# S5 mixer: scratch and power tables moved to PSUM, new bank plan, new GLU split and hand-written issue order

A Trainium2 kernel in Tile, reviewed for correctness before it was run.

## The reference

~~~python
import math
import jax, jax.numpy as jnp
from jax import lax
import numpy as np
D_MODEL = 1024
BATCH = 1
SEQ = 512
DEPTH = 2
N_MIXERS = 2
SSM_GROUP = 16
SSM_GROUPS = D_MODEL // SSM_GROUP
SSM_STATE = 64
DT_MIN = 1e-3
DT_MAX = 1e-1
SSM_C_STD = 0.5
SB_HEADS = 16
SB_HEAD_DIM = D_MODEL // SB_HEADS
Q_BLOCK = 128
FFN_HIDDEN = -(-8 * D_MODEL // (3 * 256)) * 256
DEEPNORM_ALPHA = (2 * DEPTH) ** 0.25
DEEPNORM_BETA = (8 * DEPTH) ** -0.25
LN_EPS = 1e-5
N_SSM_LAYERS = (DEPTH + 1) // 2
N_SB_LAYERS = DEPTH // 2
kernel_name = "interleaved_s5_stickbreaking_deepnorm"
def layer_norm(x, g, b):
    xf = x.astype(jnp.float32)
    mu = jnp.mean(xf, axis=-1, keepdims=True)
    var = jnp.mean(jnp.square(xf - mu), axis=-1, keepdims=True)
    y = (xf - mu) * lax.rsqrt(var + LN_EPS) * g.astype(jnp.float32) + b.astype(jnp.float32)
    return y.astype(x.dtype)
def _cmul(ar, ai, br, bi):
    return ar * br - ai * bi, ar * bi + ai * br
def _ssm_combine(left, right):
    alr, ali, blr, bli = left
    arr, ari, brr, bri = right
    ar, ai = _cmul(arr, ari, alr, ali)
    br, bi = _cmul(arr, ari, blr, bli)
    return ar, ai, br + brr, bi + bri
def s5_mixer(x, a_re, a_im, log_dt, b_re, b_im, c_re, c_im, d_skip, w_glu, w_out):
    bsz, seq, _ = x.shape
    f32 = jnp.float32
    u = x.astype(f32).reshape(bsz, seq, SSM_GROUPS, SSM_GROUP)
    dt = jnp.exp(log_dt.astype(f32))[:, None]
    lam_re = jnp.minimum(a_re.astype(f32), -1e-4)
    lam_im = a_im.astype(f32)
    mag = jnp.exp(lam_re * dt)
    lbar_re = mag * jnp.cos(lam_im * dt)
    lbar_im = mag * jnp.sin(lam_im * dt)
    den = lam_re * lam_re + lam_im * lam_im
    num_re = lbar_re - 1.0
    num_im = lbar_im
    coef_re = (num_re * lam_re + num_im * lam_im) / den
    coef_im = (num_im * lam_re - num_re * lam_im) / den
    bb_re, bb_im = _cmul(coef_re[..., None], coef_im[..., None],
                         b_re.astype(f32), b_im.astype(f32))
    bu_re = jnp.einsum('blgh,gph->lbgp', u, bb_re)
    bu_im = jnp.einsum('blgh,gph->lbgp', u, bb_im)
    a_seq_re = jnp.broadcast_to(lbar_re, (seq, 1, SSM_GROUPS, SSM_STATE))
    a_seq_im = jnp.broadcast_to(lbar_im, (seq, 1, SSM_GROUPS, SSM_STATE))
    _, _, s_re, s_im = lax.associative_scan(
        _ssm_combine, (a_seq_re, a_seq_im, bu_re, bu_im), axis=0)
    y = (jnp.einsum('lbgp,ghp->blgh', s_re, c_re.astype(f32))
         - jnp.einsum('lbgp,ghp->blgh', s_im, c_im.astype(f32)))
    y = y.reshape(bsz, seq, D_MODEL) + d_skip.astype(f32) * x.astype(f32)
    h = jax.nn.gelu(y).astype(x.dtype)
    val, gate = jnp.split(h @ w_glu, 2, axis=-1)
    z = val * jax.nn.sigmoid(gate)
    return (z @ w_out).astype(x.dtype)
def stick_breaking_mixer(x, w_qkv, w_o):
    bsz, seq, _ = x.shape
    f32 = jnp.float32
    q, k, v = jnp.split(x @ w_qkv, 3, axis=-1)
    to_heads = lambda t: t.reshape(bsz, seq, SB_HEADS, SB_HEAD_DIM).transpose(0, 2, 1, 3)
    q, k, v = to_heads(q), to_heads(k), to_heads(v)
    scale = SB_HEAD_DIM ** -0.5
    outs = []
    for blk in range(seq // Q_BLOCK):
        q0 = blk * Q_BLOCK
        kv_len = q0 + Q_BLOCK
        qb = q[:, :, q0:kv_len].astype(f32)
        kb = k[:, :, :kv_len].astype(f32)
        vb = v[:, :, :kv_len]
        z = jnp.einsum('bhqd,bhkd->bhqk', qb, kb) * scale
        t_idx = q0 + jnp.arange(Q_BLOCK)[:, None]
        s_idx = jnp.arange(kv_len)[None, :]
        past = s_idx < t_idx
        log_beta = jax.nn.log_sigmoid(z)
        log_1m_beta = jnp.where(past, jax.nn.log_sigmoid(-z), 0.0)
        between = lax.cumsum(log_1m_beta, axis=3, reverse=True) - log_1m_beta
        weights = jnp.where(past, jnp.exp(log_beta + between), 0.0)
        outs.append(jnp.einsum('bhqk,bhkd->bhqd', weights.astype(vb.dtype), vb))
    o = jnp.concatenate(outs, axis=2)
    o = o.transpose(0, 2, 1, 3).reshape(bsz, seq, D_MODEL)
    return (o @ w_o).astype(x.dtype)
def swiglu_ffn(x, w_gu, w_down):
    g, u = jnp.split(x @ w_gu, 2, axis=-1)
    return (jax.nn.silu(g) * u) @ w_down
def setup_inputs(seed: int = 0) -> dict:
    key = jax.random.key(seed)
    ks = jax.random.split(key, 24)
    f32 = jnp.float32
    nrm = lambda k, shape, std: jax.random.normal(k, shape, f32) * std
    G, P, H, D, F = SSM_GROUPS, SSM_STATE, SSM_GROUP, D_MODEL, FFN_HIDDEN
    x = jax.random.normal(ks[0], (BATCH, SEQ, D), f32)
    ssm_a_re = -0.5 + nrm(ks[1], (N_SSM_LAYERS, G, P), 0.01)
    ssm_a_im = (math.pi * jnp.arange(P, dtype=f32))[None, None, :] + nrm(ks[2], (N_SSM_LAYERS, G, P), 0.01)
    ssm_log_dt = jax.random.uniform(ks[3], (N_SSM_LAYERS, G), f32,
                                    minval=math.log(DT_MIN), maxval=math.log(DT_MAX))
    ssm_b_re = nrm(ks[4], (N_SSM_LAYERS, G, P, H), (2 * H) ** -0.5)
    ssm_b_im = nrm(ks[5], (N_SSM_LAYERS, G, P, H), (2 * H) ** -0.5)
    ssm_c_re = nrm(ks[6], (N_SSM_LAYERS, G, H, P), SSM_C_STD)
    ssm_c_im = nrm(ks[7], (N_SSM_LAYERS, G, H, P), SSM_C_STD)
    ssm_d = nrm(ks[8], (N_SSM_LAYERS, D), 1.0)
    ssm_w_glu = nrm(ks[9], (N_SSM_LAYERS, D, 2 * D), D ** -0.5)
    ssm_w_out = nrm(ks[10], (N_SSM_LAYERS, D, D), D ** -0.5 * DEEPNORM_BETA)
    sb_w_qkv = nrm(ks[11], (N_SB_LAYERS, D, 3 * D), D ** -0.5)
    sb_w_o = nrm(ks[12], (N_SB_LAYERS, D, D), D ** -0.5 * DEEPNORM_BETA)
    ffn_w_gu = nrm(ks[13], (DEPTH, D, 2 * F), D ** -0.5)
    ffn_w_down = nrm(ks[14], (DEPTH, F, D), F ** -0.5 * DEEPNORM_BETA)
    ln_mix_g = 1.0 + nrm(ks[15], (DEPTH, D), 0.02)
    ln_mix_b = nrm(ks[16], (DEPTH, D), 0.02)
    ln_ffn_g = 1.0 + nrm(ks[17], (DEPTH, D), 0.02)
    ln_ffn_b = nrm(ks[18], (DEPTH, D), 0.02)
    return {"x": x,
            "ssm_a_re": ssm_a_re, "ssm_a_im": ssm_a_im, "ssm_log_dt": ssm_log_dt,
            "ssm_b_re": ssm_b_re, "ssm_b_im": ssm_b_im,
            "ssm_c_re": ssm_c_re, "ssm_c_im": ssm_c_im, "ssm_d": ssm_d,
            "ssm_w_glu": ssm_w_glu, "ssm_w_out": ssm_w_out,
            "sb_w_qkv": sb_w_qkv, "sb_w_o": sb_w_o,
            "ffn_w_gu": ffn_w_gu, "ffn_w_down": ffn_w_down,
            "ln_mix_g": ln_mix_g, "ln_mix_b": ln_mix_b,
            "ln_ffn_g": ln_ffn_g, "ln_ffn_b": ln_ffn_b}
def reference(x, ssm_a_re, ssm_a_im, ssm_log_dt, ssm_b_re, ssm_b_im, ssm_c_re, ssm_c_im,
              ssm_d, ssm_w_glu, ssm_w_out, sb_w_qkv, sb_w_o, ffn_w_gu, ffn_w_down,
              ln_mix_g, ln_mix_b, ln_ffn_g, ln_ffn_b):
    h = x
    for i in range(DEPTH):
        j = i // N_MIXERS
        if i % N_MIXERS == 0:
            mix = s5_mixer(h, ssm_a_re[j], ssm_a_im[j], ssm_log_dt[j], ssm_b_re[j], ssm_b_im[j],
                           ssm_c_re[j], ssm_c_im[j], ssm_d[j], ssm_w_glu[j], ssm_w_out[j])
        else:
            mix = stick_breaking_mixer(h, sb_w_qkv[j], sb_w_o[j])
        h = layer_norm(DEEPNORM_ALPHA * h + mix, ln_mix_g[i], ln_mix_b[i])
        h = layer_norm(DEEPNORM_ALPHA * h + swiglu_ffn(h, ffn_w_gu[i], ffn_w_down[i]),
                       ln_ffn_g[i], ln_ffn_b[i])
    return h
_drawn_inputs = setup_inputs
def setup_inputs(seed=0):
    import zlib
    import numpy as np
    out = dict(_drawn_inputs(seed))
    spreads = {}
    factors = {'ssm_a_re': 200.0,
     'ssm_a_im': 27.792,
     'ssm_log_dt': 29.248,
     'ssm_b_re': 38.304,
     'ssm_b_im': 38.104,
     'ssm_c_re': 38.016,
     'ssm_c_im': 38.208}
    for name, (base, spread) in spreads.items():
        noise = np.random.default_rng([zlib.crc32(name.encode()), seed]).standard_normal(out[name].shape)
        drawn = base * np.exp(spread * noise) if base else spread * noise
        out[name] = __import__('jax').numpy.asarray(drawn.astype(out[name].dtype))
    for name, factor in factors.items():
        out[name] = (out[name] * factor).astype(out[name].dtype)
    return out
~~~

## The kernel before

This version passed the check below.

Parts that the change does not touch are left out, as marked.

~~~python
from contextlib import ExitStack
import numpy as np
import concourse.bass as bass
import concourse.tile as tile
from concourse import mybir
from concourse.masks import make_identity
F32 = mybir.dt.float32
F32R = mybir.dt.float32r
I32 = mybir.dt.int32
AF = mybir.ActivationFunctionType
ALU = mybir.AluOpType
PSUM = bass.MemoryType.PSUM
DRAM = bass.MemoryType.DRAM
S = 512
D = 1024
KD = D // 128
F = 2816
KF = F // 128
L = 8
NCH = S // L
NBLK = 4
GB = 8
ALPHA = 4.0 ** 0.25
EPS = 1e-5
MAGIC = 12582912.0
# ... lines 26 to 28 left out
EXP_C = [0.5000000047890585, 0.16666666788260256, 0.04166634948672058,
         0.00833328299952925, 0.0013941390965014097, 0.00019907927025168405]
TWO_PI = [6.28125, 0.001934051513671875, 1.255422830581665e-06, 2.430840251310684e-10]
SIN_C = [-0.16666666616669903, 0.008333330968149696, -0.00019840860340756522,
         2.75252239787796e-06, -2.388836207101544e-08]
COS_C = [-0.4999999999987624, 0.04166666663072917, -0.001388888719057367,
         2.4801293451850785e-05, -2.753430371190801e-07, 2.004312773824119e-09]
MUL, ADD, SUB = ALU.mult, ALU.add, ALU.subtract
def glu_items(text):
    first = [(int(w[0]), [int(q) for q in w[1:]]) for w in text.split()]
    keep = [i for i, _ in first[-2:]]
    left = lambda i: [q for q in range(4) if not any(i == t and q in qs for t, qs in first)]
    order = keep + [i for i, _ in first[:-2] if i not in keep]
    order = list(dict.fromkeys(order))
    order += [i for i in range(8) if i not in order]
    return first, [(i, left(i)) for i in order]
GLU_FIRST, GLU_LAST = glu_items(
    "30 50 10 40 60 51 41 11 201 312 0012 70 612")
SSM_ORDER = (
    "e0 g0 j0 h0 t0 i0 T0 M0 m0 B0 k0 r0 g1 j1 b0 s0 t1 h1 i1 p e1 g2 T1 d2 n0 M1 y0 z0 e2 l0 k1 j2 m1 p "
    "r1 s1 t2 u1 n1 u1 T2 u1 p g3 e3 m2 h2 u1 M2 y1 i2 t3 p z1 u1 k2 l1 u1 j3 n2 r2 p u1 u1 u1 s2 h3 i3 "
    "y2 T3 z2 p l2 p k3 p M3 n3 m3 r3 s3 u1 u1 p p p y3 p w0 p p z3 l3 w2 p p"
)
TNX = {0: 0, 1: 1, 2: 0}
RING = 37
NRES = 8
TLAG, ALAG = 2, 5
SIDE_PACE = 2.24
def rsqrt(nc, tmp, var):
    V = nc.vector
    mk = lambda n, t=F32: tmp.tile([128, 1], t, tag=f"rq_{n}", name=f"rq_{n}", bufs=2)
# ... lines 60 to 97 left out
def sincos_precise(nc, tmp, th, sn, cs):
# ... lines 99 to 116 left out
    for ca, cb in zip(SIN_C[-2::-1] + [None], COS_C[-2::-1]):
        if ca is not None:
            V.scalar_tensor_tensor(out=a, in0=a, scalar=ca, in1=z, op0=ALU.add, op1=ALU.mult)
            yield
# ... lines 121 to 130 left out
ATT_MAIN = [("qk", 0), ("qk", 1), ("v", 0), ("qk", 2), ("qk", 3), ("v", 1), ("qk", 4), ("qk", 5), ("v", 2),
            ("qk", 6), ("qk", 7), ("v", 3)]
class Ring:
    def __init__(self, pool, n):
        self.pool, self.free, self.n = pool, list(range(n)), 0
        self.slot = {}
    def get(self, name, dtype=F32R):
        i = self.free.pop(0)
        self.n += 1
        t = self.pool.tile([128, 1024], dtype, tag=f"s{i}", bufs=1, name=f"{name}_{self.n}")
        self.slot[t.name] = i
        return t
    def put(self, *ts):
        for t in ts:
            self.free.append(self.slot.pop(t.name))
# ... lines 146 to 158 left out
class Weights:
# ... lines 160 to 165 left out
    def add(self, ap):
        self.src.append(ap)
        return len(self.src) - 1
    def load(self, upto):
        while self.loaded <= min(upto, len(self.src) - 1):
            t = self.ring.get("raw", F32)
            self.nc.sync.dma_start(out=t, in_=self.src[self.loaded])
            self.raw[self.loaded] = t
            self.loaded += 1
    def pump(self, upto):
        nc = self.nc
        upto = min(upto, len(self.src) - 1)
# ... lines 178 to 196 left out
class Trunk:
    def __init__(self, tc, io, ctx):
        self.tc, self.nc, self.io = tc, tc.nc, io
        nc, E = tc.nc, ctx.enter_context
        self.const = E(tc.tile_pool(name="const", bufs=1))
        self.tmp = E(tc.tile_pool(name="tmp", bufs=2))
        self.ring = Ring(E(tc.tile_pool(name="ring", bufs=1)), RING)
        self.ps = E(tc.tile_pool(name="ps", bufs=1, space=PSUM)).tile([128, 8, 512], F32, name="psum")
        self.ident = self.const.tile([128, 128], F32, name="ident")
        make_identity(nc, self.ident)
        self.xres = self.const.tile([128, 4, D], F32, name="xres")
        self.xh = self.const.tile([128, KD, S], F32R, name="xh")
        self.xl = self.const.tile([128, KD, S], F32R, name="xl")
        self.w0 = self.const.tile([128, 768], F32R, name="w0")
# ... lines 211 to 229 left out
    def add_ffn(self, l):
        ws, io = self.ws, self.io
        self.c_gu[l] = [[ws.add(io["w_gu"][l, i, v]) for v in range(2)] for i in range(KF)]
        self.c_dn[l] = [ws.add(io["w_down"][l, k]) for k in range(KF)]
    def split(self, h, l, src):
        self.nc.scalar.activation(h, src, AF.Copy)
        self.nc.vector.tensor_tensor(out=l, in0=src, in1=h.bitcast(F32), op=SUB)
    def mm3(self, out, sh, sl, mh, ml, first, last):
        mm = self.nc.tensor.matmul
        mm(out=out, lhsT=sh, rhs=mh, start=first, stop=False)
        mm(out=out, lhsT=sl, rhs=mh, start=False, stop=False)
        mm(out=out, lhsT=sh, rhs=ml, start=False, stop=last)
    def fm(self, out, hl, cols=slice(0, S)):
        wh = hl[0].rearrange("p (k m) -> p k m", k=KD)
        wl = hl[1].rearrange("p (k m) -> p k m", k=KD)
        for k in range(KD):
            self.mm3(out[:, cols], wh[:, k], wl[:, k], self.xh[:, k, cols], self.xl[:, k, cols], k == 0, k == KD - 1)
            yield
    def tm(self, t, hl, sh, sl, first, last, cols=((0, 512), (512, 1024))):
        ts = slice(t * 128, t * 128 + 128)
        mm = self.nc.tensor.matmul
# ... lines 251 to 256 left out
    COLS = [[(0, 512), (512, 1024)], [(0, 512), (512, 768), (768, 1024)]]
# ... lines 258 to 262 left out
    def ln(self, t, cols, out=None):
# ... lines 264 to 267 left out
        st = tmp.tile([128, D // w, 6], F32, tag=f"st{w}", name="st")
# ... lines 269 to 272 left out
        mv = tmp.tile([128, 2], F32, tag="mv", name="mv")
# ... lines 274 to 285 left out
    def tr(self, t):
        nc = self.nc
        c = slice(t * 128, t * 128 + 128)
        for n in range(2):
# ... lines 290 to 294 left out
            self.split(self.xh[:, ks, c], self.xl[:, ks, c], pt)
    def tail(self, tiles, nxt, out=None, lag=1, fine=False):
        def store(t):
            if out is None:
# ... lines 299 to 328 left out
    def ffn(self, l, nxt, out=None):
        nc, ws, ring = self.nc, self.ws, self.ring
        hid = []
        for i in range(KF):
# ... lines 333 to 340 left out
            s = self.tmp.tile([128, S], F32, tag="s", name="s")
            nc.scalar.activation(s, self.ps[:, b], AF.Silu)
            nc.vector.tensor_tensor(out=s, in0=s, in1=self.ps[:, b + 1], op=MUL)
            t = ring.get("hid")
            self.split(t[:, 0:S], t[:, S:2 * S], s)
            hid.append(t)
        self.ln_load(self.io["ln_ffn_g"][l], self.io["ln_ffn_b"][l])
        nres = NRES
        part = lambda k: (hid[k][:, 0:S], hid[k][:, S:2 * S])
        for k in range(KF - nres):
            c = self.c_dn[l][k]
            hl = ws.get(c)
            for t in (2, 3, 0, 1):
                self.tm(t, hl, *part(k), k == 0, False)
            ws.done(c)
            ring.put(hid[k])
        cs = [self.c_dn[l][k] for k in range(KF - nres, KF)]
        tiles = []
        for t in range(4):
# ... lines 360 to 363 left out
            for n, c, i in todo:
                    k = KF - nres + i
                    def f(t=t, n=n, c=c, i=i, k=k):
                        hl = ws.get(cs[i], 2 if t == 0 else 0)
                        self.tm(t, hl, *part(k), False, k == KF - 1, (c,))
                        if t == 3 and n == 1:
                            ws.done(cs[i])
                            ring.put(hid[k])
                        if n == 1 and i == 3 and t > 0 and t < 3:
                            ws.pump(cs[-1] + 2 * t)
                    steps.append(f)
            tiles.append(steps)
        self.tail(tiles, nxt, out)
    def ffn_first(self, l):
        def run(i, cols):
            if cols.stop == S:
                self.ws.pump(self.c_gu[l][1][1] + 3 + i)
            for v in range(2):
                c = self.c_gu[l][i][v]
# ... lines 383 to 385 left out
                if cols.stop == S:
                    self.ws.done(c)
        return [lambda cols, i=i: run(i, cols) for i in range(2)]
    def ssm(self):
        tc, nc, io, ring, ws = self.tc, self.nc, self.io, self.ring, self.ws
        V, G_ = nc.vector, nc.gpsimd
        ident = self.ident
        tt = lambda o, a, b, op, e=V: e.tensor_tensor(out=o, in0=a, in1=b, op=op)
        NG = 32
        sx = ExitStack()
        pk = Packer(ring)
        dr = sx.enter_context(tc.tile_pool(name="ssmd", bufs=1, space=DRAM))
        small = lambda n: pk(NG)
        cube = lambda n: pk(NG * n).rearrange("p (g n) -> p g n", n=n)
        def table(e, gs):
            n = gs.stop - gs.start
            t = pk(3 * n * 9).rearrange("p (a g n) -> p a g n", a=3, n=9)
            e.memset(t[:, 0:3:2, :, 0:1], 0.0)
            e.memset(t[:, 1:2, :, 0:1], 1.0)
            return t
        scr_ = ring.get("scr", F32)
        scr = [scr_[:, i * 512:(i + 1) * 512] for i in range(2)]
        todo_ = [2]
        def scr_done():
            todo_[0] -= 1
            if not todo_[0]:
                ring.put(scr_)
        half = lambda t, i: t[:, i * NG * L:(i + 1) * NG * L].rearrange("p (a g n) -> p a g n", a=2, n=4)
        P_, Q_ = ([half(t, i) for t in scr] for i in range(2))
        first, rest_ = slice(0, GB), slice(GB, NG)
        pwt, lev = {}, {}
        for gs in (first, rest_):
            pwt[gs.start] = table(V, gs)
            lev[gs.start] = table(G_, gs), table(G_, gs)
        gt_ = pk(2 * NG * L).rearrange("p (a g n) -> p a g n", a=2, n=L)
        gu_ = scr[0].rearrange("p (a g n) -> p a g n", a=2, n=L)
        par = pk(3 * NG).rearrange("p (a g) -> p a g", a=3)
        nc.sync.dma_start(out=par, in_=io["par"])
        ldt, are, aim = par[:, 0], par[:, 1], par[:, 2]
        bb, cc = ring.get("bb", F32), ring.get("cc", F32)
        nc.sync.dma_start(out=bb, in_=io["b"])
        nc.sync.dma_start(out=cc, in_=io["c"])
        bre, bim = (bb[:, i * 512:(i + 1) * 512].rearrange("p (g h) -> p g h", h=16) for i in range(2))
        cre, cim = (cc[:, i * 512:(i + 1) * 512].rearrange("p (g h) -> p g h", h=16) for i in range(2))
        xs = self.xres.rearrange("p a b -> p (a b)").rearrange("p (g c) -> p g c", g=64)
        for hf in range(4):
            gsl = slice(hf * 16, hf * 16 + 16)
            nc.sync.dma_start(out=xs[:, gsl], in_=io["xs"][:, gsl])
        dd = pk(NBLK * 64).rearrange("p (b s h) -> p b s h", b=NBLK, s=4)
        nc.sync.dma_start(out=dd, in_=io["d_diag"])
        kd = dr.tile([NBLK, 16, 32, 240], F32, name="kd")
        zero = pk(112)
        G_.memset(zero, 0.0)
        nc.sync.dma_start(out=kd.rearrange("b (s c) h t -> (c h) (b s) t", c=4)[:, :, 0:112],
                          in_=zero.unsqueeze(1).to_broadcast([128, NBLK * 4, 112]))
        dt, mag, th, lre, lmd = (small(n) for n in ("dt", "mag", "th", "lre", "lmd"))
        sn, cs = small("sn"), small("cs")
# ... lines 443 to 452 left out
        for _ in range(3):
            tt(q1, src[1], src[1], MUL, G_)
            tt(s8, src[0], src[1], MUL, G_)
            G_.tensor_scalar(out=c8, in0=q1, scalar1=-2.0, scalar2=1.0, op0=MUL, op1=ADD)
            tt(s8, s8, s8, ADD, G_)
            src = (c8, s8)
        def levels(gs):
            lo, hi = lev[gs.start]
            for t, r, i in ((lo, c8[:, gs], s8[:, gs]), (hi, lo[:, 1, :, 8], lo[:, 2, :, 8])):
                G_.tensor_scalar(out=t[:, 0, :, 1], in0=i, scalar1=-1.0, scalar2=None, op0=MUL)
                G_.tensor_copy(t[:, 1, :, 1], r)
                G_.tensor_copy(t[:, 2, :, 1], i)
                merge(cpowers(G_, t, P_[1], Q_[1], 2))
        levels(first)
        nr, den, t1, t2, t3, t4, cfr, cfi = (small(n) for n in ("nr", "den", "t1", "t2", "t3", "t4", "cfr", "cfi"))
        l1, l2 = small("l1"), small("l2")
        tt(t1, lre, lre, MUL)
        tt(t2, aim, aim, MUL)
        tt(den, t1, t2, ADD)
        V.reciprocal(den, den)
        def one(gs):
            t = pwt[gs.start]
            tt(t[:, 1, :, 1], mag[:, gs], cs[:, gs], MUL)
            tt(t[:, 2, :, 1], mag[:, gs], sn[:, gs], MUL)
            V.scalar_tensor_tensor(out=t[:, 0, :, 1], in0=sn[:, gs], scalar=-1.0, in1=mag[:, gs], op0=MUL, op1=MUL)
        def coef():
            tt(l1, mag, cs, MUL)
            yield
            tt(l2, mag, sn, MUL)
            yield
            V.tensor_scalar(out=nr, in0=l1, scalar1=1.0, scalar2=None, op0=SUB)
            yield
            for o, a, b, op in ((t3, l2, aim, MUL), (t4, l2, lre, MUL), (t1, nr, lre, MUL), (t2, nr, aim, MUL),
                                (t1, t1, t3, ADD), (t4, t4, t2, SUB), (cfr, t1, den, MUL), (cfi, t4, den, MUL)):
                tt(o, a, b, op)
                yield
        def powers(gs):
            one(gs)
            merge(cpowers(V, pwt[gs.start], P_[0], Q_[0], 4), coef() if gs is first else iter(()))
            n = gs.stop - gs.start
            b8 = lambda c: c[:, gs].unsqueeze(1).unsqueeze(3).to_broadcast([128, 2, n, L])
            p = pwt[gs.start]
            tt(gt_[:, :, gs], p[:, 1:3, :, 0:L], b8(cfr), MUL)
            tt(gu_[:, :, gs], p[:, 0:2, :, 0:L], b8(cfi), MUL)
            tt(gt_[:, :, gs], gt_[:, :, gs], gu_[:, :, gs], ADD)
        powers(first)
        V.tensor_scalar(out=cim, in0=cim, scalar1=-1.0, scalar2=None, op0=MUL)
        v4 = lambda t: t.rearrange("p (j n h) -> p j n h", j=GB, n=L)
        h3 = lambda t, i: t[:, i * 512:(i + 1) * 512].rearrange("p (j c) -> p j c", j=GB)
        st = [dict() for _ in range(NBLK)]
        def outer(o, pw, a, gs, part, sign, ns=slice(0, L)):
            n = ns.stop - ns.start
            u = ring.get("u", F32)
            o, v = (v4(t)[:, :, ns] for t in (o, u))
            p0, p1 = (t[:, :, ns].unsqueeze(3).to_broadcast([128, GB, n, 16]) for t in pw)
            a0, a1 = (t[:, gs].unsqueeze(2).to_broadcast([128, GB, n, 16]) for t in (a if part == 0 else a[::-1]))
            tt(o, p0, a0, MUL)
            tt(v, p1, a1, MUL)
            tt(o, o, v, SUB if (sign > 0) == (part == 0) else ADD)
            ring.put(u)
        def tab(t, b):
            return (t[0], slice(0, GB)) if b == 0 else (t[GB], slice((b - 1) * GB, b * GB))
        def f_g(b, c=0, ns=None):
            gs = slice(b * GB, b * GB + GB)
            g = st[b].setdefault("g", [])
            if len(g) <= c:
                g.append(ring.get("g", F32))
            n0 = st[b].get(("n", c), 0)
            ns = slice(n0, ns or L)
            outer(g[c], (gt_[:, 0, gs], gt_[:, 1, gs]), (bre, bim), gs, c, 1, ns)
            st[b]["n", c] = ns.stop
        def f_h(b, c=0):
            gs = slice(b * GB, b * GB + GB)
            h = st[b].setdefault("h", [])
            h.append(ring.get("h", F32))
            t, o = tab(pwt, b)
            outer(h[c], (t[:, 1, o, 1:], t[:, 2, o, 1:]), (cre, cim), gs, c, -1)
        def p_t(b, c=0):
            g = st[b]["g"]
            gt = st[b]["gt", c] = ring.get("gt", F32)
            for hf in range(2):
                pt = self.ps[:, hf].rearrange("p (j m) -> p j m", j=4)
                for j in range(4):
                    nc.tensor.transpose(out=pt[:, j], in_=g[c][:, (hf * 4 + j) * 128:(hf * 4 + j + 1) * 128], identity=ident)
                nc.scalar.activation(gt[:, hf * 512:(hf + 1) * 512], self.ps[:, hf], AF.Copy)
            g_done(b)
        def p_m(b, c=0):
            v = self.ps[:, 2:4].rearrange("p a (j c) -> p a j c", j=GB)
            gt = st[b]["gt", c]
            for j in range(GB):
                for g2 in range(2):
                    p0 = g2 * 64
                    nc.tensor.matmul(out=v[p0:p0 + 64, c, j], lhsT=gt[:, j * 128 + p0:j * 128 + p0 + 64],
                                     rhs=xs[:, g2 * NG + b * GB + j], start=True, stop=True)
            ring.put(gt)
        def p_d(n):
            for _ in range(n):
                nc.tensor.matmul(out=self.ps[:, 7, 0:128], lhsT=ident, rhs=ident, start=True, stop=True)
        def g_done(b):
            st[b]["gn"] = st[b].get("gn", 0) + 1
            if st[b]["gn"] == 3:
                ring.put(*st[b]["g"])
        def p_k(b):
            g, h = st[b]["g"], [v4(t) for t in st[b]["h"]]
            g0 = b * GB
            kp = self.ps[:, 0].rearrange("p (s t) -> p s t", s=4)
            for slot in range(4):
                for lo in range(2):
                    for c, (c0, gg, hh) in enumerate(((cre, g[0], h[0]), (cim, g[1], h[1]))):
                        for ct in range(4):
                            j, g2 = (slot * 4 + ct) // 2, ct % 2
                            rows = slice(g2 * 64, g2 * 64 + 64)
                            o = kp[ct * 32:ct * 32 + 32, slot]
                            nc.tensor.matmul(out=o[:, 16:] if lo else o[:, 0:16],
                                             lhsT=gg[rows, j * 128:j * 128 + 32],
                                             rhs=hh[rows, j, 0:L - 1].rearrange("p n h -> p (n h)") if lo else c0[rows, g0 + j],
                                             start=c == 0, stop=c == 1)
            g_done(b)
            ksb = ring.get("ksb", F32)
            k4 = ksb[:, 0:512].rearrange("p (s t) -> p s t", s=4)
            nc.scalar.activation(k4, kp, AF.Copy)
            tt(k4[:, :, 0:16], dd[:, b], k4[:, :, 0:16], ADD, G_)
            nc.sync.dma_start(out=kd[b, :, :, 112:240].rearrange("(s c) h t -> (c h) s t", c=4), in_=k4)
            ring.put(ksb)
        def f_n(b):
            if b in TNX:
                half = (self.xl, self.xh)[TNX[b]][:, 4:8].rearrange("p k t -> p (k t)").bitcast(F32)
                tn = [half[:, :1024], half[:, 1024:]]
                for n in range(L):
                    nc.sync.dma_start(out=half[n * 16:(n + 1) * 16].rearrange("p (g t) -> p g t", g=16),
                                      in_=kd[b, :, 0:16, n * 16:n * 16 + 128].rearrange("g h t -> h g t"))
            else:
                tn = [ring.get("tn", F32) for _ in range(2)]
                for hf in range(2):
                    for n in range(L):
                        nc.sync.dma_start(out=tn[hf][n * 16:(n + 1) * 16].rearrange("p (g t) -> p g t", g=8),
                                          in_=kd[b, hf * 8:hf * 8 + 8, 0:16, n * 16:n * 16 + 128].rearrange("g h t -> h g t"))
            st[b]["tn"] = tn
        def f_e(b):
            gs = slice(b * GB, b * GB + GB)
            e, u, r8 = ring.get("e", F32), ring.get("eu", F32), ring.get("r8", F32)
            q4 = lambda t, i: t[:, i * 512:(i + 1) * 512].rearrange("p (j a b) -> p j a b", j=GB, a=8)
            (lo, hi), o = tab(lev, b)
            A = lambda t: t[:, o, 0:8].unsqueeze(3).to_broadcast([128, GB, 8, 8])
            B = lambda t: t[:, o, 0:8].unsqueeze(2).to_broadcast([128, GB, 8, 8])
            lr, li, hr, hi = lo[:, 1], lo[:, 2], hi[:, 1], hi[:, 2]
            tt(q4(e, 0), A(hr), B(lr), MUL, G_)
            tt(q4(u, 0), A(hi), B(li), MUL, G_)
            tt(q4(e, 1), A(hr), B(li), MUL, G_)
            tt(q4(u, 1), A(hi), B(lr), MUL, G_)
            tt(q4(e, 0), q4(e, 0), q4(u, 0), SUB, G_)
            tt(q4(e, 1), q4(e, 1), q4(u, 1), ADD, G_)
            ring.put(u)
            r = r8.rearrange("p (c j n) -> p c j n", c=2, j=GB)[:, :, :, 1:]
            m = m8[:, gs].unsqueeze(1).unsqueeze(3).to_broadcast([128, 2, GB, NCH - 1])
            nc.scalar.activation(r, m, AF.Copy)
            G_.memset(r8.rearrange("p (a c) -> p a c", c=NCH)[:, :, 0:1], 0.0)
            st[b]["e"], st[b]["r8"] = e, r8
        def f_r(b):
            e = st[b]["e"]
            e2 = lambda i: e[:, i * 512:(i + 1) * 512].unsqueeze(1).to_broadcast([128, 2, 512])
            w, x = ring.get("w", F32), ring.get("x", F32)
            w2, x2 = (t.rearrange("p (c n) -> p c n", c=2) for t in (w, x))
            v2 = self.ps[:, 2:4]
            tt(w2, e2(0), v2, MUL)
            tt(x2[:, ::-1], e2(1), v2, MUL)
            tt(w2[:, 0], w2[:, 0], x2[:, 0], ADD)
            tt(w2[:, 1], w2[:, 1], x2[:, 1], SUB)
            st[b]["wx"] = w, x
        def f_s(b):
            e, r8 = st[b]["e"], st[b]["r8"]
            w, x = st[b]["wx"]
            c4 = lambda t: t.rearrange("p (c j n) -> p c j n", c=2, j=GB)
            e4 = lambda i: h3(e, i)[:, :, lo].unsqueeze(1).to_broadcast([128, 2, GB, NCH - 1])
            lo, hi = slice(0, NCH - 1), slice(1, NCH)
            w2, x2 = (t.rearrange("p (c n) -> p c n", c=2) for t in (w, x))
            V.tensor_tensor_scan(x, r8, w, 0.0, MUL, ADD)
            s = ring.get("s", F32)
            s4, w4, x4 = c4(s), c4(w), c4(x)
            G_.memset(s.rearrange("p (a c) -> p a c", c=NCH)[:, :, 0:1], 0.0)
            tt(s4[:, :, :, hi], e4(0), x4[:, :, :, lo], MUL)
            tt(w4[:, ::-1, :, lo], e4(1), x4[:, :, :, lo], MUL)
            tt(s4[:, 0, :, hi], s4[:, 0, :, hi], w4[:, 0, :, lo], SUB)
            tt(s4[:, 1, :, hi], s4[:, 1, :, hi], w4[:, 1, :, lo], ADD)
            ring.put(w, x, e, r8)
            st[b]["s"] = s
        def p_y(b):
            tn, s, h = st[b]["tn"], st[b]["s"], st[b]["h"]
            yp = self.ps[:, 4:6].rearrange("p a (j t) -> p (a j) t", j=4)
            for j in range(GB):
                for step in range(3):
                    for g2 in range(2):
                        p0, idx = g2 * 64, j * 2 + g2
                        rows = slice(p0, p0 + 64)
                        if step == 0:
                            a, m_ = xs[:, g2 * NG + b * GB + j], tn[idx // 8][:, (idx % 8) * 128:(idx % 8 + 1) * 128]
                        else:
                            a = s[rows, (step - 1) * 512 + j * 64:(step - 1) * 512 + j * 64 + 64]
                            m_ = h[step - 1][rows, j * 128:(j + 1) * 128]
                        nc.tensor.matmul(out=yp[rows, j], lhsT=a, rhs=m_, start=step == 0, stop=step == 2)
            ring.put(s, *h)
            if b not in TNX:
                ring.put(*tn)
            ysb = ring.get("ysb", F32)
            y4 = ysb.rearrange("p (i j h) -> p j i h", i=L, j=GB)
            for hf in range(2):
                js = slice(hf * 4, hf * 4 + 4)
                nc.scalar.activation(y4[:, js], yp[:, js].rearrange("p j (i h) -> p j i h", i=L), AF.Copy)
            st[b]["ysb"] = ysb
        def p_z(b):
            ysb = st[b]["ysb"]
            yt = self.ps[:, 4:6].rearrange("p a (i m) -> p (a i) m", i=4)
            for i in range(L):
                nc.tensor.transpose(out=yt[:, i], in_=ysb[:, i * 128:(i + 1) * 128], identity=ident)
            ring.put(ysb)
            hg = ring.get("hg", F32)
            for g2 in range(2):
                o = hg[:, g2 * 512:(g2 + 1) * 512].rearrange("p (c i) -> p i c", i=L)[:, ::-1, ::-1]
                nc.scalar.activation(o, yt[:, :, g2 * 64:g2 * 64 + 64], AF.Gelu_apprx_tanh)
            hg2 = hg.rearrange("p (a t) -> p a t", a=2)
            st[b]["hg"], st[b]["hg2"] = hg, hg2
            nc.scalar.activation(self.xh[:, 2 * b:2 * b + 2], hg2, AF.Copy)
        def f_l(b):
            tt(self.xl[:, 2 * b:2 * b + 2], st[b]["hg2"], self.xh[:, 2 * b:2 * b + 2].bitcast(F32), SUB)
            ring.put(st[b]["hg"])
        part, zt = {}, [None] * 8
        def glu(i, qs, banks, start=True, stop=True):
            w = []
            for q in qs:
                c, half = self.c_glu[i, q]
                hl = ws.get(c, 0)
                w.append([t[:, half * 512:(half + 1) * 512].rearrange("p (k v m) -> p k v m", k=2, v=2) for t in hl])
            for v in (1, 0):
                for n, q in enumerate(qs):
                    for k in range(2):
                        kt = 2 * q + k
                        self.mm3(self.ps[:, banks + v], w[n][0][:, k, v], w[n][1][:, k, v], self.xh[:, kt], self.xl[:, kt],
                                 n == 0 and k == 0 and start, n == len(qs) - 1 and k == 1 and stop)
            for q in qs:
                c, half = self.c_glu[i, q]
                if half == 1:
                    ws.done(c)
        def glu_keep(i, banks):
            t = ring.get("part", F32)
            for v in (1, 0):
                nc.scalar.activation(t[:, v * S:v * S + S], self.ps[:, banks + v], AF.Copy)
            part.setdefault(i, []).append(t)
        def glu_add():
            for i, a in part.items():
                while len(a) > 1:
                    t = a.pop()
                    tt(a[0], a[0], t, ADD, G_)
                    ring.put(t)
        def glu_end(i, banks):
            s = self.tmp.tile([128, S], F32, tag="s", name="s")
            if i in part:
                z = part[i][0][:, :S]
                tt(s, part[i][0][:, S:], self.ps[:, banks + 1], ADD)
                nc.scalar.activation(s, s, AF.Sigmoid)
                tt(z, z, self.ps[:, banks], ADD)
                tt(s, s, z, MUL)
                ring.put(part[i][0])
            else:
                nc.scalar.activation(s, self.ps[:, banks + 1], AF.Sigmoid)
                tt(s, s, self.ps[:, banks], MUL)
            zt[i] = ring.get("zt")
            self.split(zt[i][:, 0:S], zt[i][:, S:], s)
        first = list(GLU_FIRST)
        def glu_some(n):
            for _ in range(n):
                i, qs = first.pop(0)
                glu(i, qs, 6)
                glu_keep(i, 6)
        def rest(banks):
            i, qs = first.pop(0)
            glu(i, qs, banks, stop=False)
        fs = dict(g=f_g, j=lambda b: f_g(b, 1), i=lambda b: f_h(b, 1), G=lambda b: (f_g(b, 0, 2), f_g(b, 1, 2)), d=p_d, t=p_t, T=lambda b: p_t(b, 1), m=p_m, M=lambda b: p_m(b, 1), e=f_e, h=f_h, k=p_k, r=f_r, y=p_y, l=f_l, n=f_n, s=f_s, z=p_z, B=lambda b: (powers(rest_), scr_done()), b=lambda b: (levels(rest_), scr_done()))
        ET = mybir.EngineType
        with tc.manual_schedule(engines={ET.PE, ET.DVE, ET.Activation, ET.Pool, ET.SP}):
            for w in SSM_ORDER.split():
                if w[0] == "u":
                    glu_some(1)
                elif w[0] == "w":
                    rest(int(w[1]))
                elif w == "a":
                    glu_add()
                elif w == "p":
                    ws.pump(ws.split)
                elif w == "L":
                    ws.load(ws.loaded)
                else:
                    fs[w[0]](int(w[1]))
        glu_add()
        ring.put(bb, cc)
        pk.close()
        sx.close()
        nc.sync.dma_start(out=self.xres, in_=io["x_rev"])
        self.ln_load(io["ln_mix_g"][0], io["ln_mix_b"][0])
        self.glu, self.glu_end, self.zt = glu, glu_end, zt
    def ssm_end(self, nxt):
        for n, (i, qs) in enumerate(GLU_LAST):
            banks = (0, 2, 4, 6)[n % 4]
            self.glu(i, qs, banks, start=n > 1)
            self.glu_end(i, banks)
            self.ws.l_eng = self.nc.gpsimd
            self.ws.pump(self.c_glu[i, qs[-1]][0] + 2 + n)
            self.ws.l_eng = None
        self.proj(self.c_out, self.zt, nxt, order=[i for i, _ in GLU_LAST])
    def proj(self, chunks, yt, nxt, order=None, begun=0):
        ws, ring = self.ws, self.ring
        order = order or list(range(KD))
        tiles = []
        for t in range(4):
            steps = []
            todo = [(m, c, n) for m, c in enumerate(self.COLS[t == 3]) for n in range(KD)]
            if t == 0:
                todo.sort(key=lambda a: a[2])
            for m, c, n in todo:
                    k = order[n]
                    if t < 2 and n < begun:
                        continue
                    def f(t=t, n=n, k=k, m=m, c=c):
                        hl = ws.get(chunks[k], 0)
                        self.tm(t, hl, yt[k][:, 0:S], yt[k][:, S:], n == 0, n == KD - 1, (c,))
                        if t == 3 and m == 2:
                            ws.done(chunks[k])
                            ring.put(yt[k])
                        if m == 1 and n == 3 and t > 0 and t < 3:
                            ws.pump(chunks[-1] + 2 * t)
                    steps.append(f)
            tiles.append(steps)
        self.tail(tiles, nxt, lag=2 if begun else 1, fine=True)
    def att_q(self, bank, v, st):
        nc, V, ring = self.nc, self.nc.vector, self.ring
        ps = self.ps[:, bank]
        if v == 0:
            qs = st["qs"] = ring.get("qs")
            q = qs.rearrange("p (h t) -> p h t", h=2)
            for h in range(2):
                r, w = slice(h * 64, h * 64 + 64), slice(64 - h * 64, 128 - h * 64)
                nc.scalar.activation(q[r, h], ps[r], AF.Copy, scale=0.125)
                V.scalar_tensor_tensor(out=q[w, h], in0=ps[r], scalar=0.125, in1=q[r, h].bitcast(F32), op0=MUL, op1=SUB)
        else:
            ks, kl = st["ks"], st["kl"] = ring.get("ks"), ring.get("kl")
            k = ks.rearrange("p (h t) -> p h t", h=2)
            for h in range(2):
                r, w = slice(h * 64, h * 64 + 64), slice(64 - h * 64, 128 - h * 64)
                nc.scalar.activation(k[r, h], ps[r], AF.Copy)
                V.tensor_tensor(out=kl[r, 0:S], in0=ps[r], in1=k[r, h].bitcast(F32), op=SUB)
                V.tensor_copy(k[w, h], k[r, h].bitcast(F32))
    def att_first(self, st):
        def run(i, cols):
            if cols.stop == S:
                self.ws.pump(self.c_qk[1][1] + 2 + i)
            for v in range(2):
                c = self.c_qk[i][v]
# ... lines 809 to 811 left out
                if cols.stop == S:
                    self.ws.done(c)
                    self.att_q(2 * i + v, v, st[i])
        return [lambda cols, i=i: run(i, cols) for i in range(2)]
    def attention(self, st0):
        nc, ring, ws, ps = self.nc, self.ring, self.ws, self.ps
        V, G_ = nc.vector, nc.gpsimd
        st = st0 + [dict() for _ in range(6)]
        vq, oT, ready = {}, [None] * 8, {("qk", 0): 0, ("qk", 1): 0}
        z0 = ring.get("z0", F32)
        G_.memset(z0[:, 0:256], 0.0)
        G_.tensor_copy(self.w0.rearrange("p (a t) -> p a t", t=192)[:, :, 128:],
                       z0[:, 0:256].rearrange("p (a t) -> p a t", t=64))
        ring.put(z0)
        dms = ring.get("dm", F32)
        dm = [dms[:, 0:S], dms[:, 0:384], dms[:, S:S + 384]]
        G_.memset(dms, 0.0)
        for c0, n in ((0, 129), (S, 128), (S + 128, 129)):
            G_.affine_select(out=dms[:, c0:c0 + n], in_=dms[:, c0:c0 + n], compare_op=ALU.not_equal, fill=1.0,
                             base=1, pattern=[[-1, n]], channel_multiplier=1)
        SEGS = [[(0, 0, 512)], [(1, 0, 384)], [(3, 0, 128), (2, 128, 256)]]
        def z_(k):
# ... lines 834 to 837 left out
            z = ps[:, 2:4]
            pad = 64 if u == 2 else 0
            for qb, off, n in segs:
                qc, kc, o = slice(qb * 128, qb * 128 + 128), slice(qb * 128, S), slice(pad + off, pad + off + n)
# ... lines 842 to 860 left out
            ring.put(s["nb", u])
        def t_(k, part):
            p, u = divmod(k, 3)
            s = st[p]
# ... lines 865 to 963 left out
        for r in main():
            now[0] += 1
            while j < len(side) and (r == "wait" or SIDE_PACE * j <= now[0]):
                f, need, _ = side[j]
                if r != "wait" and need and ready.get(need, 9999) + 2 > now[0]:
                    break
                f()
# ... lines 971 to 1006 left out
def trunk(tc, io):
    ET = mybir.EngineType
    with ExitStack() as ctx:
        T = Trunk(tc, io, ctx)
# ... lines 1011 to 1019 left out
def host_layout(x, ssm_a_re, ssm_a_im, ssm_log_dt, ssm_b_re, ssm_b_im, ssm_c_re, ssm_c_im, ssm_d,
                ssm_w_glu, ssm_w_out, sb_w_qkv, sb_w_o, ffn_w_gu, ffn_w_down,
                ln_mix_g, ln_mix_b, ln_ffn_g, ln_ffn_b):
    A = lambda a: np.asarray(a)
# ... lines 1024 to 1060 left out
def kernel(**inputs):
# ... lines 1062 to 1065 left out
    io = {k: nc.dram_tensor(k, a.shape, mybir.dt.from_np(a.dtype), kind="ExternalInput").ap()
          for k, a in arrays.items()}
    io["out"] = nc.dram_tensor("out_0_dram", (4, 128, D), F32, kind="ExternalOutput").ap()
# ... lines 1069 to 1074 left out
~~~

## The change

The change takes the S5 mixer's elementwise scratch out of the SBUF ring and keeps it in idle PSUM banks: the per-block power tables in bank 1, the outer-product and scan temporaries in banks 4 and 5, and the state inputs, scan products and outputs in banks 2 and 3. The skip-connection diagonal is added on TensorE by an identity matmul inside the kernel-table accumulation, which removes a GpSimd add. GLU partial sums, gating and the hi/lo split work in place in PSUM. The issue order and GLU work list are rewritten to match, with weight splits sent explicitly to GpSimd or VectorE.

~~~diff
--- before.py
+++ after.py
@@ -42,13 +42,13 @@
     order = list(dict.fromkeys(order))
     order += [i for i in range(8) if i not in order]
     return first, [(i, left(i)) for i in order]
 GLU_FIRST, GLU_LAST = glu_items(
-    "30 50 10 40 60 51 41 11 201 312 0012 70 612")
+    "30 50 10 40 60 20 51 41 21 001 112 312 7012 612")
 SSM_ORDER = (
-    "e0 g0 j0 h0 t0 i0 T0 M0 m0 B0 k0 r0 g1 j1 b0 s0 t1 h1 i1 p e1 g2 T1 d2 n0 M1 y0 z0 e2 l0 k1 j2 m1 p "
-    "r1 s1 t2 u1 n1 u1 T2 u1 p g3 e3 m2 h2 u1 M2 y1 i2 t3 p z1 u1 k2 l1 u1 j3 n2 r2 p u1 u1 u1 s2 h3 i3 "
-    "y2 T3 z2 p l2 p k3 p M3 n3 m3 r3 s3 u1 u1 p p p y3 p w0 p p z3 l3 w2 p p"
+    "c0 e0 g0 j0 t0 h0 T0 b0 i0 m0 M0 e1 k0 n0 r0 s0 p y0 B0 c1 p g1 t1 z0 j1 T1 l0 u1 e2 p u1 h1 m1 M1 i1 k1 n1 u1 "
+    "p r1 u1 s1 y1 c2 g2 p u1 j2 z1 t2 T2 h2 u1 m2 M2 i2 l1 k2 n2 p r2 u1 u1 a e3 p s2 y2 c3 g3 u1 p j3 z2 t3 T3 h3 "
+    "u1 a m3 M3 i3 l2 k3 n3 r3 p u1 u1 p s3 y3 p w0 q a z3 w4 l3 q q"
 )
 TNX = {0: 0, 1: 1, 2: 0}
 RING = 37
 NRES = 8
@@ -417,8 +417,13 @@
         for gs in (first, rest_):
             pwt[gs.start] = table(V, gs)
             lev[gs.start] = table(G_, gs), table(G_, gs)
         gt_ = pk(2 * NG * L).rearrange("p (a g n) -> p a g n", a=2, n=L)
+        ptab = [self.ps[:, 1, i * 256:i * 256 + 256].rearrange("p (t a g n) -> p t a g n", t=2, a=2, n=L)
+                for i in range(2)]
+        U = self.ps[:, 4:6]
+        V_ = self.ps[:, 2:4]
+        flat = lambda t: t.rearrange("p a b -> p (a b)")
         gu_ = scr[0].rearrange("p (a g n) -> p a g n", a=2, n=L)
         par = pk(3 * NG).rearrange("p (a g) -> p a g", a=3)
         nc.sync.dma_start(out=par, in_=io["par"])
         ldt, are, aim = par[:, 0], par[:, 1], par[:, 2]
@@ -493,49 +498,44 @@
             b8 = lambda c: c[:, gs].unsqueeze(1).unsqueeze(3).to_broadcast([128, 2, n, L])
             p = pwt[gs.start]
             tt(gt_[:, :, gs], p[:, 1:3, :, 0:L], b8(cfr), MUL)
             tt(gu_[:, :, gs], p[:, 0:2, :, 0:L], b8(cfi), MUL)
-            tt(gt_[:, :, gs], gt_[:, :, gs], gu_[:, :, gs], ADD)
+            tt(ptab[0][:, 0] if gs is first else gt_[:, :, gs], gt_[:, :, gs], gu_[:, :, gs], ADD)
         powers(first)
         V.tensor_scalar(out=cim, in0=cim, scalar1=-1.0, scalar2=None, op0=MUL)
         v4 = lambda t: t.rearrange("p (j n h) -> p j n h", j=GB, n=L)
         h3 = lambda t, i: t[:, i * 512:(i + 1) * 512].rearrange("p (j c) -> p j c", j=GB)
         st = [dict() for _ in range(NBLK)]
-        def outer(o, pw, a, gs, part, sign, ns=slice(0, L)):
-            n = ns.stop - ns.start
-            u = ring.get("u", F32)
-            o, v = (v4(t)[:, :, ns] for t in (o, u))
-            p0, p1 = (t[:, :, ns].unsqueeze(3).to_broadcast([128, GB, n, 16]) for t in pw)
-            a0, a1 = (t[:, gs].unsqueeze(2).to_broadcast([128, GB, n, 16]) for t in (a if part == 0 else a[::-1]))
+        def tab(t, b):
+            return (t[0], slice(0, GB)) if b == 0 else (t[GB], slice((b - 1) * GB, b * GB))
+        def a_c(b):
+            t, o = tab(pwt, b)
+            if b:
+                nc.scalar.activation(ptab[b % 2][:, 0], gt_[:, :, b * GB:b * GB + GB], AF.Copy)
+            nc.scalar.activation(ptab[b % 2][:, 1], t[:, 1:3, o, 1:], AF.Copy)
+        def outer(o, pw, a, gs, part, sign):
+            o, v = v4(o), v4(flat(U))
+            p0, p1 = (pw[:, i].unsqueeze(3).to_broadcast([128, GB, L, 16]) for i in range(2))
+            a0, a1 = (t[:, gs].unsqueeze(2).to_broadcast([128, GB, L, 16]) for t in (a if part == 0 else a[::-1]))
             tt(o, p0, a0, MUL)
             tt(v, p1, a1, MUL)
             tt(o, o, v, SUB if (sign > 0) == (part == 0) else ADD)
-            ring.put(u)
-        def tab(t, b):
-            return (t[0], slice(0, GB)) if b == 0 else (t[GB], slice((b - 1) * GB, b * GB))
-        def f_g(b, c=0, ns=None):
-            gs = slice(b * GB, b * GB + GB)
+        def f_g(b, c=0):
             g = st[b].setdefault("g", [])
-            if len(g) <= c:
-                g.append(ring.get("g", F32))
-            n0 = st[b].get(("n", c), 0)
-            ns = slice(n0, ns or L)
-            outer(g[c], (gt_[:, 0, gs], gt_[:, 1, gs]), (bre, bim), gs, c, 1, ns)
-            st[b]["n", c] = ns.stop
+            g.append(ring.get("g", F32))
+            outer(g[c], ptab[b % 2][:, 0], (bre, bim), slice(b * GB, b * GB + GB), c, 1)
         def f_h(b, c=0):
-            gs = slice(b * GB, b * GB + GB)
             h = st[b].setdefault("h", [])
             h.append(ring.get("h", F32))
-            t, o = tab(pwt, b)
-            outer(h[c], (t[:, 1, o, 1:], t[:, 2, o, 1:]), (cre, cim), gs, c, -1)
+            outer(h[c], ptab[b % 2][:, 1], (cre, cim), slice(b * GB, b * GB + GB), c, -1)
         def p_t(b, c=0):
             g = st[b]["g"]
             gt = st[b]["gt", c] = ring.get("gt", F32)
             for hf in range(2):
-                pt = self.ps[:, hf].rearrange("p (j m) -> p j m", j=4)
+                pt = self.ps[:, 6 * hf].rearrange("p (j m) -> p j m", j=4)
                 for j in range(4):
                     nc.tensor.transpose(out=pt[:, j], in_=g[c][:, (hf * 4 + j) * 128:(hf * 4 + j + 1) * 128], identity=ident)
-                nc.scalar.activation(gt[:, hf * 512:(hf + 1) * 512], self.ps[:, hf], AF.Copy)
+                nc.scalar.activation(gt[:, hf * 512:(hf + 1) * 512], self.ps[:, 6 * hf], AF.Copy)
             g_done(b)
         def p_m(b, c=0):
             v = self.ps[:, 2:4].rearrange("p a (j c) -> p a j c", j=GB)
             gt = st[b]["gt", c]
@@ -565,14 +565,15 @@
                             o = kp[ct * 32:ct * 32 + 32, slot]
                             nc.tensor.matmul(out=o[:, 16:] if lo else o[:, 0:16],
                                              lhsT=gg[rows, j * 128:j * 128 + 32],
                                              rhs=hh[rows, j, 0:L - 1].rearrange("p n h -> p (n h)") if lo else c0[rows, g0 + j],
-                                             start=c == 0, stop=c == 1)
+                                             start=c == 0, stop=c == 1 and lo > 0)
+                    if not lo:
+                        nc.tensor.matmul(out=kp[:, slot, 0:16], lhsT=ident, rhs=dd[:, b, slot], start=False, stop=True)
             g_done(b)
             ksb = ring.get("ksb", F32)
             k4 = ksb[:, 0:512].rearrange("p (s t) -> p s t", s=4)
             nc.scalar.activation(k4, kp, AF.Copy)
-            tt(k4[:, :, 0:16], dd[:, b], k4[:, :, 0:16], ADD, G_)
             nc.sync.dma_start(out=kd[b, :, :, 112:240].rearrange("(s c) h t -> (c h) s t", c=4), in_=k4)
             ring.put(ksb)
         def f_n(b):
             if b in TNX:
@@ -610,36 +611,33 @@
             st[b]["e"], st[b]["r8"] = e, r8
         def f_r(b):
             e = st[b]["e"]
             e2 = lambda i: e[:, i * 512:(i + 1) * 512].unsqueeze(1).to_broadcast([128, 2, 512])
-            w, x = ring.get("w", F32), ring.get("x", F32)
-            w2, x2 = (t.rearrange("p (c n) -> p c n", c=2) for t in (w, x))
-            v2 = self.ps[:, 2:4]
-            tt(w2, e2(0), v2, MUL)
-            tt(x2[:, ::-1], e2(1), v2, MUL)
-            tt(w2[:, 0], w2[:, 0], x2[:, 0], ADD)
-            tt(w2[:, 1], w2[:, 1], x2[:, 1], SUB)
-            st[b]["wx"] = w, x
+            w = ring.get("w", F32)
+            w2 = w.rearrange("p (c n) -> p c n", c=2)
+            tt(w2, e2(0), V_, MUL)
+            tt(U[:, ::-1], e2(1), V_, MUL)
+            tt(V_[:, 0], w2[:, 0], U[:, 0], ADD)
+            tt(V_[:, 1], w2[:, 1], U[:, 1], SUB)
+            ring.put(w)
         def f_s(b):
             e, r8 = st[b]["e"], st[b]["r8"]
-            w, x = st[b]["wx"]
             c4 = lambda t: t.rearrange("p (c j n) -> p c j n", c=2, j=GB)
             e4 = lambda i: h3(e, i)[:, :, lo].unsqueeze(1).to_broadcast([128, 2, GB, NCH - 1])
             lo, hi = slice(0, NCH - 1), slice(1, NCH)
-            w2, x2 = (t.rearrange("p (c n) -> p c n", c=2) for t in (w, x))
-            V.tensor_tensor_scan(x, r8, w, 0.0, MUL, ADD)
+            V.tensor_tensor_scan(flat(U), r8, flat(V_), 0.0, MUL, ADD)
             s = ring.get("s", F32)
-            s4, w4, x4 = c4(s), c4(w), c4(x)
-            G_.memset(s.rearrange("p (a c) -> p a c", c=NCH)[:, :, 0:1], 0.0)
+            s4, w4, x4 = c4(s), c4(flat(V_)), c4(flat(U))
+            V.memset(s.rearrange("p (a c) -> p a c", c=NCH)[:, :, 0:1], 0.0)
             tt(s4[:, :, :, hi], e4(0), x4[:, :, :, lo], MUL)
             tt(w4[:, ::-1, :, lo], e4(1), x4[:, :, :, lo], MUL)
             tt(s4[:, 0, :, hi], s4[:, 0, :, hi], w4[:, 0, :, lo], SUB)
             tt(s4[:, 1, :, hi], s4[:, 1, :, hi], w4[:, 1, :, lo], ADD)
-            ring.put(w, x, e, r8)
+            ring.put(e, r8)
             st[b]["s"] = s
         def p_y(b):
             tn, s, h = st[b]["tn"], st[b]["s"], st[b]["h"]
-            yp = self.ps[:, 4:6].rearrange("p a (j t) -> p (a j) t", j=4)
+            yp = V_.rearrange("p a (j t) -> p (a j) t", j=4)
             for j in range(GB):
                 for step in range(3):
                     for g2 in range(2):
                         p0, idx = g2 * 64, j * 2 + g2
@@ -660,9 +658,9 @@
                 nc.scalar.activation(y4[:, js], yp[:, js].rearrange("p j (i h) -> p j i h", i=L), AF.Copy)
             st[b]["ysb"] = ysb
         def p_z(b):
             ysb = st[b]["ysb"]
-            yt = self.ps[:, 4:6].rearrange("p a (i m) -> p (a i) m", i=4)
+            yt = V_.rearrange("p a (i m) -> p (a i) m", i=4)
             for i in range(L):
                 nc.tensor.transpose(out=yt[:, i], in_=ysb[:, i * 128:(i + 1) * 128], identity=ident)
             ring.put(ysb)
             hg = ring.get("hg", F32)
@@ -671,10 +669,10 @@
                 nc.scalar.activation(o, yt[:, :, g2 * 64:g2 * 64 + 64], AF.Gelu_apprx_tanh)
             hg2 = hg.rearrange("p (a t) -> p a t", a=2)
             st[b]["hg"], st[b]["hg2"] = hg, hg2
             nc.scalar.activation(self.xh[:, 2 * b:2 * b + 2], hg2, AF.Copy)
-        def f_l(b):
-            tt(self.xl[:, 2 * b:2 * b + 2], st[b]["hg2"], self.xh[:, 2 * b:2 * b + 2].bitcast(F32), SUB)
+        def f_l(b, e=V):
+            tt(self.xl[:, 2 * b:2 * b + 2], st[b]["hg2"], self.xh[:, 2 * b:2 * b + 2].bitcast(F32), SUB, e)
             ring.put(st[b]["hg"])
         part, zt = {}, [None] * 8
         def glu(i, qs, banks, start=True, stop=True):
             w = []
@@ -704,20 +702,20 @@
                     tt(a[0], a[0], t, ADD, G_)
                     ring.put(t)
         def glu_end(i, banks):
             s = self.tmp.tile([128, S], F32, tag="s", name="s")
+            z, y = self.ps[:, banks], self.ps[:, banks + 1]
             if i in part:
-                z = part[i][0][:, :S]
-                tt(s, part[i][0][:, S:], self.ps[:, banks + 1], ADD)
-                nc.scalar.activation(s, s, AF.Sigmoid)
-                tt(z, z, self.ps[:, banks], ADD)
-                tt(s, s, z, MUL)
-                ring.put(part[i][0])
+                p = part[i][0]
+                tt(y, p[:, S:], y, ADD)
+                nc.scalar.activation(s, y, AF.Sigmoid)
+                tt(z, p[:, :S], z, ADD)
+                ring.put(p)
             else:
-                nc.scalar.activation(s, self.ps[:, banks + 1], AF.Sigmoid)
-                tt(s, s, self.ps[:, banks], MUL)
+                nc.scalar.activation(s, y, AF.Sigmoid)
+            tt(z, s, z, MUL)
             zt[i] = ring.get("zt")
-            self.split(zt[i][:, 0:S], zt[i][:, S:], s)
+            self.split(zt[i][:, 0:S], zt[i][:, S:], z)
         first = list(GLU_FIRST)
         def glu_some(n):
             for _ in range(n):
                 i, qs = first.pop(0)
@@ -725,9 +723,16 @@
                 glu_keep(i, 6)
         def rest(banks):
             i, qs = first.pop(0)
             glu(i, qs, banks, stop=False)
-        fs = dict(g=f_g, j=lambda b: f_g(b, 1), i=lambda b: f_h(b, 1), G=lambda b: (f_g(b, 0, 2), f_g(b, 1, 2)), d=p_d, t=p_t, T=lambda b: p_t(b, 1), m=p_m, M=lambda b: p_m(b, 1), e=f_e, h=f_h, k=p_k, r=f_r, y=p_y, l=f_l, n=f_n, s=f_s, z=p_z, B=lambda b: (powers(rest_), scr_done()), b=lambda b: (levels(rest_), scr_done()))
+        def pump(e):
+            ws.l_eng = e
+            ws.pump(ws.split)
+            ws.l_eng = None
+        fs = dict(c=a_c, g=f_g, j=lambda b: f_g(b, 1), h=f_h, i=lambda b: f_h(b, 1), d=p_d, t=p_t,
+                  T=lambda b: p_t(b, 1), m=p_m, M=lambda b: p_m(b, 1), e=f_e, k=p_k, r=f_r, y=p_y, l=f_l,
+                  L=lambda b: f_l(b, G_), n=f_n, s=f_s, z=p_z,
+                  B=lambda b: (powers(rest_), scr_done()), b=lambda b: (levels(rest_), scr_done()))
         ET = mybir.EngineType
         with tc.manual_schedule(engines={ET.PE, ET.DVE, ET.Activation, ET.Pool, ET.SP}):
             for w in SSM_ORDER.split():
                 if w[0] == "u":
@@ -735,12 +740,10 @@
                 elif w[0] == "w":
                     rest(int(w[1]))
                 elif w == "a":
                     glu_add()
-                elif w == "p":
-                    ws.pump(ws.split)
-                elif w == "L":
-                    ws.load(ws.loaded)
+                elif w in "pq":
+                    pump(G_ if w == "p" else V)
                 else:
                     fs[w[0]](int(w[1]))
         glu_add()
         ring.put(bb, cc)
@@ -750,14 +753,12 @@
         self.ln_load(io["ln_mix_g"][0], io["ln_mix_b"][0])
         self.glu, self.glu_end, self.zt = glu, glu_end, zt
     def ssm_end(self, nxt):
         for n, (i, qs) in enumerate(GLU_LAST):
-            banks = (0, 2, 4, 6)[n % 4]
+            banks = (0, 4, 2, 6)[n % 4]
             self.glu(i, qs, banks, start=n > 1)
             self.glu_end(i, banks)
-            self.ws.l_eng = self.nc.gpsimd
             self.ws.pump(self.c_glu[i, qs[-1]][0] + 2 + n)
-            self.ws.l_eng = None
         self.proj(self.c_out, self.zt, nxt, order=[i for i, _ in GLU_LAST])
     def proj(self, chunks, yt, nxt, order=None, begun=0):
         ws, ring = self.ws, self.ring
         order = order or list(range(KD))
~~~

## The check

The check is the build for the chip, then a run in the instruction-level simulator with its race detector on. The run must end, and the outputs must be finite and agree with the reference within bounds. The ways it can end:

A. it passes
B. a data race: two accesses to the same memory (SBUF, PSUM or DRAM) that nothing orders, a PSUM bank conflict among them
C. a semaphore race: a wait that different increments can meet, or an increment or clear that is not ordered with a wait and can change what the wait sees
D. deadlock or hang: instructions wait on each other for ever, whether the build finds the cycle, the simulator stops, or the run times out
E. NaN or inf turns up in an output or on the way
F. wrong values: finite, but they differ from the reference by more than the check allows
G. a read of memory that was never written or still holds another tile's data, or an access out of bounds
H. the build refuses the kernel: no space, an operand or instruction that the hardware rules do not allow, or a check of the builder such as low-precision accumulation
I. the chip stops the program with an error

## The review, before the run

**PSUM map, the largest risk.**
- Bank 0 holds the first half of `p_t` and all of `p_k`. Bank 1 holds `ptab`. Banks 2-3 are `V_`, banks 4-5 are `U`. Bank 6 holds the second half of `p_t`, and `glu_some` uses 6-7.
- `V_` must run m, M, r, s, y, z before the next m. The order string gives `m0 M0 … r0 s0 p y0 … z0 … m1`, then `z1 … m2`, `z2 … m3`, and `z3` last. No block cuts in.
- `U` carries nothing between steps. `f_r` consumes it into `V_`, `f_s` fills it again by the scan, and `outer` writes all 1024 columns before reading. The `i1` between `M1` and `r1` is therefore harmless. `w4` follows `s3`.
- `ptab[b % 2]`: c1 follows i0, c2 follows i1, c3 follows i2. Each also sits behind the previous block's `p_y` copies on ScalarE, which wait on VectorE's scan. c0 shares bank 1 with the VectorE write in `powers(first)`; Tile's same-bank tracking of the one `ps` tile must order that pair.
- `w0` takes banks 0-1 after `k3` and `i3`.

**One PSUM input per VectorE instruction.** The Trainium skill's PSUM page says a second PSUM input reads as zeros.
- `outer`: table times SBUF, then `tt(o, o, v, …)` with `o` in SBUF.
- `f_r`: `e2` and `w2` are SBUF.
- Scan: `r8` is SBUF and `flat(V_)` is PSUM. `f_s` pairs `e4` with `x4`, then `s4` with `w4`.
- `glu_end`: `p` or `s` with `y` or `z`. `split` pairs `z` with SBUF `h`.
- None has two PSUM inputs. No GpSimd instruction touches PSUM: the `L` entry is unused, and `glu_add` and the pump work on SBUF. All writes are fp32.

**Written bits in `p_k`.** For each slot with `lo == 0`, every quadrant gets a start matmul (c=0), an accumulate (c=1), then `lhsT=ident, rhs=dd[:, b, slot]` with `start=False` over the same 16 columns. No start falls in between, so the bits are set and it adds. The `lo == 1` start clears bits only after that sum is complete. `dd` is `[p, b, s, 16]`, the same elements the removed add used. Mixing full-row and half-row matmuls in one bank already occurs in `p_y`.

**GLU counts.**
- 14 items: 12 `u1` tokens plus `w0` and `w4`.
- Columns: 9+2+2+2+3+2 = 20 first and 12 last, 32 in all or 16 chunks.
- GLU_LAST starts with 7 then 6, matching `w0` (i=7, bank 0) and `w4` (i=6, bank 4) under `(0, 4, 2, 6)` and `start=n > 1`.
- q=1 is first needed at the 7th u, after l1. q=2 is first needed at the 11th, after l2.
- `p` and `q` split 14 chunks, and `w4` needs index 9.

**Ring.** `u` and `x` are gone, and `w` is freed inside `f_r`. Partials peak at 9, against 11 before, because `a` merges midway. The worst visible place, near `h3`, is about 31 slots plus raw loads, against 37. Frees follow last uses: g after t, T, k; h after k and y; e after s. Waits point backward in program order, so no cycle appears.

**Other reuse.** The `xl` and `xh` halves lent to `tn`: n2 follows y0, z2 follows y1, l2 follows y2. `gs is first` still holds for `powers(first)`, since `first` is rebound only later. `B0` precedes c1, and `b0` precedes e1.

**Shapes.** A `ptab` half is 2·2·8·8 = 256 columns. `t[:, 1:3, o, 1:]` is [128, 2, 8, 8]. `flat` joins contiguous banks.

**Numerics.** The arithmetic stays fp32, with the same signs in `f_r` and `f_s`.

**Least trust.** VectorE instructions now write two PSUM banks at once, some with a reversed step (`U[:, ::-1]`, `w4[:, ::-1]`), and the scan writes PSUM. This relies on the builder accepting them and on bank tracking covering the reversed span. The weight and host packing code is not shown; it must derive from the GLU lists.

A 0.80, B 0.05, C 0.01, D 0.02, E 0.01, F 0.04, G 0.02, H 0.04, I 0.01

Forecast: A

## The result

The version passed the check. It also gave the right result on a Trainium2 chip.

## Which parts matter

Each of these was run through the same check:

- the change without its part at lines 569 to 624 (from `start=c == 0, stop=c == 1)`) of the kernel before: was refused by the build ("IndexError: pop from empty list /   line 748, in ssm: fs[w[0]](int(w[1])) /   line 733, in <lambda>: T=lambda b: p_t(b, 1), m=p_m, M=lambda b: p_m(b, 1), e=f_e, k=p_k, r=f_r, y=p_y, l=f_l,")

## Why

The check passed and a Trainium2 chip gave the right result. What follows is a reading of the printed code; one variant was also run.

**Banks 2-3 (`V_`).** Within a block, TensorE fills them in `p_m`. VectorE rotates them in `f_r` and scans them in `f_s`, then `p_y` and `p_z` reuse them. The string keeps each life whole: `z0` precedes `m1`, `z1` precedes `m2`, `z2` precedes `m3`. An `m1` moved ahead of `z0` would have lost its output to block 0's transposes in `p_z` (not run).

**Banks 4-5 (`U`).** Before `w4`, nothing in them lives from one step to the next. `f_r` ends its use with `tt(V_[:, 1], w2[:, 1], U[:, 1], SUB)`, `f_s` rewrites `U` by the scan, and `outer` writes all of it before reading. So `i1` between `M1` and `r1` is harmless.

**Two PSUM inputs.** The Trainium skill's PSUM page says a VectorE instruction reads its second PSUM input as zeros, with no error. In `f_r` both products read `V_` against SBUF `e`. The sums read SBUF `w2` against `U`. That is why `w` stays in the ring. With `w` in PSUM as well, the sums would have had two PSUM inputs (not run). `outer`, `f_s` and `glu_end` also have at most one PSUM input per VectorE instruction.

**Bank 1 (`ptab`).** `a_c(b)` overwrites the half that block b-2 used. `c2` follows `i0`, and it also follows `y1` on ScalarE, whose matmuls need block 1's scan on VectorE. For `c0` and `powers(first)`, two engines write one bank; dependency tracking on the single `ps` tile orders them.

**The diagonal in `p_k`.** For `lo == 0`, all four quadrants get a start and an accumulating matmul. Then `lhsT=ident, rhs=dd[:, b, slot]` adds with `start=False` on the same columns. The `lo == 1` start clears written-bits only after that sum is complete. Placed after the `lo` loop, the identity matmul would on the chip have found clear bits and overwritten the sum (not run).

**Ring slots, and the run.** The variant drops lines 569 to 624. It restores the old `f_r`, which takes `w` and `x` and stores them, and the line that fetches them in `f_s`. The rest of `f_s` stays new and ends with `ring.put(e, r8)`, so two slots are lost per block. The line numbers 733 and 748 agree: each is one more than in the full version. The failing frame is a lambda; of the two on line 733, `T` and `M`, only `T` leads to a `ring.get`, so `free.pop(0)` ran dry in `p_t(b, 1)`.

`T0` comes before `r0`. The leak at the failing `T` is therefore 2, 4 or 6 slots, for `T1`, `T2` or `T3`. If `Weights.pump`, most of which is not printed, takes the same slots in both versions, the full version had no more than 6 free just before that `get`. On that assumption the ring is close to full there, and in this variant the missing `put` was caught at build.

**Not settled.** The run stopped in the build, so it says nothing about the identity matmul or the values. It also split one coupled edit; the new `f_s` would have scanned unrotated `V_` in that variant (not run). Which `T` failed is not shown. No run isolates the order string, the bank plan or the GLU list.

## On a chip

The check looks for PSUM bank conflicts, but a simulator pass alone does not show how real PSUM treats two engines in one bank and quadrant at once, which by the Trainium skill's PSUM page raises an error status and mostly gives wrong data, nor what written-bits an earlier kernel left behind. Here the chip run gave the right result, which closes the question for the runs made. Nothing shown says how many runs there were or at what speed.

## The review in hindsight

The forecast was right. Two steps decided it: listing, bank by bank, the first write and last read in token order, and going through the changed VectorE instructions for a second PSUM input. The written-bits argument for `p_k` also holds on the printed loop order.

The ring paragraph is the weak one. "about 31 slots plus raw loads, against 37" leaves the raw loads uncounted, so it does not prove that the ring suffices. Likewise "`p` and `q` split 14 chunks" counts tokens correctly but assumes one chunk per pump, and most of the body of `Weights.pump` is not printed. The variant run shows the margin matters: with two slots lost per block, the build ran out. A sharper review would have named slot exhaustion at build as the main risk behind H and said that the figure could not be finished from the printed lines.

## What to carry to other kernels

When scratch moves from SBUF to PSUM, list each bank's first write and last read in issue order, and check that no VectorE instruction gains a second PSUM input, which the chip, by the Trainium skill's PSUM page, reads as zeros. When a matmul is added to an accumulation group, check that it comes before the next start in that bank and quadrant. When a producer and a consumer share a manual slot pool, edit their `get` and `put` together: the variant that restored only the `get` side ran the pool dry at build.
